# A change to a kernel

A Trainium2 kernel in Tile for eight cores. Each change is traced through the code before it is run; then its result is given, and at the end why.

## The inputs

From the reference program:

~~~python
D_MODEL = 1024
BATCH = 1
SEQ = 512
DEPTH = 1
GRID_W = 64
HEAD_DIM = 64
NA_HEADS = 8
NA_WIN_H = 8
NA_WIN_W = 16
GQA_HEADS = 8
GQA_KV_HEADS = 2
Q_BLOCK = 128
ROPE_THETA = 10000.0
PEER_HEADS = 8
PEER_NKEYS = 128
PEER_EXPERTS = PEER_NKEYS * PEER_NKEYS
PEER_QDIM = 256
PEER_HALF = PEER_QDIM // 2
PEER_TOPK = 16
PEER_CHUNK = 128
EPS = 1e-6
NA_WIDTH = NA_HEADS * HEAD_DIM
GQA_Q_WIDTH = GQA_HEADS * HEAD_DIM
GQA_KV_WIDTH = GQA_KV_HEADS * HEAD_DIM
IN_SPLITS = (NA_WIDTH, NA_WIDTH, NA_WIDTH, GQA_Q_WIDTH, GQA_KV_WIDTH, GQA_KV_WIDTH, D_MODEL, D_MODEL)
IN_WIDTH = sum(IN_SPLITS)
IN_SPLIT_POINTS = tuple(int(p) for p in np.cumsum(IN_SPLITS)[:-1])
kernel_name = "hybrid_natten_gqa_peer_encoder"
_drawn_inputs = setup_float32
def setup_float32(seed: int = 0) -> dict:
    key = jax.random.key(0)
    ks = jax.random.split(key, 16)
    f32 = jnp.float32
    nrm = lambda k, shape, scale: jax.random.normal(k, shape, f32) * scale
    return {
        "x": nrm(ks[0], (BATCH, SEQ, D_MODEL), 1.0),
        "norm1_g": 1.0 + nrm(ks[1], (DEPTH, D_MODEL), 0.1),
        "w_in": nrm(ks[2], (DEPTH, D_MODEL, IN_WIDTH), D_MODEL ** -0.5),
        "na_rpb": nrm(ks[3], (DEPTH, NA_HEADS, 2 * NA_WIN_H - 1, 2 * NA_WIN_W - 1), 0.5),
        "gqa_q_norm_g": 1.0 + nrm(ks[4], (DEPTH, HEAD_DIM), 0.1),
        "gqa_k_norm_g": 1.0 + nrm(ks[5], (DEPTH, HEAD_DIM), 0.1),
        "w_proj_a": nrm(ks[6], (DEPTH, NA_WIDTH, D_MODEL), NA_WIDTH ** -0.5),
        "w_proj_b": nrm(ks[7], (DEPTH, GQA_Q_WIDTH, D_MODEL), GQA_Q_WIDTH ** -0.5),
        "w_out": nrm(ks[8], (DEPTH, D_MODEL, D_MODEL), D_MODEL ** -0.5),
        "norm2_g": 1.0 + nrm(ks[9], (DEPTH, D_MODEL), 0.1),
        "peer_w_q": nrm(ks[10], (DEPTH, D_MODEL, PEER_HEADS * PEER_QDIM), D_MODEL ** -0.5),
        "peer_sub_keys": nrm(ks[11], (DEPTH, PEER_HEADS, 2, PEER_NKEYS, PEER_HALF), PEER_HALF ** -0.5),
        "peer_u": nrm(ks[12], (DEPTH, PEER_EXPERTS, D_MODEL), D_MODEL ** -0.5),
        "peer_v": nrm(ks[13], (DEPTH, PEER_EXPERTS, D_MODEL), PEER_HEADS ** -0.5),
        "norm_f_g": 1.0 + nrm(ks[14], (D_MODEL,), 0.1),
    }
def setup_float32(seed=0):
    import zlib
    import numpy as np
    out = dict(_drawn_inputs(seed))
    spreads = {}
    factors = {'gqa_q_norm_g': 4.656, 'gqa_k_norm_g': 4.395}
    for name, (base, spread) in spreads.items():
        noise = np.random.default_rng([zlib.crc32(name.encode()), seed]).standard_normal(out[name].shape)
        drawn = base * np.exp(spread * noise) if base else spread * noise
        out[name] = jnp.asarray(drawn.astype(out[name].dtype))
    for name, factor in factors.items():
        out[name] = (out[name] * factor).astype(out[name].dtype)
    return out
def setup_inputs():
    return {k: jnp.asarray(v).astype(jnp.bfloat16) for k, v in setup_float32(0).items()}
~~~

## The kernel

This version passes the check below. Parts that the changes do not touch are left out, as marked.

~~~python
import numpy as np
import ml_dtypes
from concourse import mybir
import concourse.bass as bass
from concourse.kernels.custom_comms.mesh import tile_mesh_alltoall_device, tile_mesh_allgather_device
BF = mybir.dt.bfloat16
F32 = mybir.dt.float32
U32 = mybir.dt.uint32
I32 = mybir.dt.int32
SYNC = mybir.DependencyInfo(mybir.DependencyClass.Sync, mybir.DependencyReason.DATA)
ALL = [list(range(8))]
A8 = ("core_a", "core_b", "hbm")
ACT = mybir.ActivationFunctionType
OP = mybir.AluOpType
AX = mybir.AxisListType
NEG = -1e30
EPS = 1e-6
def input_shard_spec():
    return {
        "peer_u": (None, A8, None),
        "peer_v": (None, A8, None),
        "na_rpb": (None, A8, None, None),
        "peer_w_q": (None, None, A8),
        "peer_sub_keys": (None, A8, None, None, None),
    }
def _tables():
# ... lines 27 to 34 left out
    q = np.arange(64)
    st = np.clip(q - 8, 0, 48)
    win = (q[None, :] >= st[:, None]) & (q[None, :] < st[:, None] + 16)
    msk = np.where(win, 0.0, NEG).astype(np.float32)
    msk = np.concatenate([msk, msk], 0)
    iota = np.broadcast_to(np.arange(128, dtype=np.float32), (128, 128))
    cb = np.concatenate([np.eye(128, dtype=np.float32), np.ones((128, 128), np.float32), iota, msk], 1)
    return np.ascontiguousarray(rope, dtype=np.float32), cb.astype(bf)
def kernel(tc, ins, outs):
    nc = tc.nc
    V, S, T, P = nc.vector, nc.scalar, nc.tensor, nc.gpsimd
    rope_np, cb_np = _tables()
    rope_d = nc.inline_tensor(rope_np, name="ropetab")
# ... lines 48 to 50 left out
    with (
        tc.sbuf_pool(name="sb", bufs=1) as sb,
        tc.psum_pool(name="ps", bufs=1) as ps,
        tc.tile_pool(name="dr", bufs=1, space=bass.MemoryType.DRAM) as dr,
        tc.manual_schedule(),
    ):
        esz = {BF: 2, F32: 4, U32: 4, I32: 4}
        MX = {}
# ... lines 59 to 61 left out
        def mk(name, shape, dt, reg, at=None):
            n = int(np.prod(shape[1:])) * esz[dt]
            n = (n + 31) // 32 * 32
            if at is None:
                at = cur[reg]
                cur[reg] += n
            MX[reg] = max(MX.get(reg, (0, '')), (at + n, name))
            return sb.tile(shape, dt, name=name, tag=name, offset=base[reg] + at)
        def tp(name):
            return ps.tile([128, 1024], BF, name=name, tag="tp", bufs=2)
        def mm(name):
            return ps.tile([128, 512], F32, name=name, tag="mm", bufs=6)
        def bcast(ap, shape):
            return ap.to_broadcast(shape)
        cb = mk("cb", [128, 448], BF, "k")
        ident, ones, iota, wmask = cb[:, 0:128], cb[:, 128:256], cb[:, 256:384], cb[:, 384:448]
        identf = mk("identf", [128, 128], F32, "k")
        onesf = mk("onesf", [128, 128], F32, "k")
        gro = mk("gro", [24, 128], BF, "k")
# ... lines 81 to 83 left out
        code = mk("code", [128, 80], U32, "k")
        keys = mk("keys", [128, 2, 128], BF, "k")
        KT = mk("KT", [128, 2, 128], BF, "k")
# ... lines 87 to 95 left out
        ropet = mk("ropet", [128, 2, 4, 64], F32, "a")
        gqk = mk("gqk", [128, 2, 64], BF, "a")
        ropeC = mk("ropeC", [128, 4, 2, 64], F32, "a")
        ropeS = mk("ropeS", [128, 4, 2, 64], F32, "a")
        T2 = mk("T2", [128, 14, 64], BF, "a")
        zrow = mk("zrow", [128, 128], BF, "a")
        wab = mk("wab", [128, 8, 1024], BF, "w")
        wout = mk("wout", [128, 8, 1024], BF, "w")
        un = [mk(f"un{i}", [128, 4, 1024], BF, "u") for i in range(4)]
        uT = sb.tile([128, 8, 2048], BF, name="uT", tag="uT", offset=base["t"])
        wq = mk("wq", [128, 8, 256], BF, "q")
        dum = mk("dum", [128, 8], F32, "k")
        epst = mk("epst", [128, 1], F32, "k")
        ones4 = mk("ones4", [128, 8], F32, "k")
        zd = dr.tile([15, 8192], BF, name="zd")
        xin = ins["x"][0].rearrange("(a p) d -> p a d", p=128)
        w_in = ins["w_in"][0].rearrange("(n p) c -> p n c", p=128)
        u_in = ins["peer_u"][0].rearrange("(i p) d -> p i d", p=128)
        v_in = ins["peer_v"][0].rearrange("(i p) d -> p i d", p=128)
        D = nc.sync.dma_start
        def wload(lo, n, off):
            D(out=wr[:, :, lo:lo + n], in_=w_in[:, :, bass.ds(off, n)])
        gains = [ins["norm1_g"][0], ins["norm2_g"][0], ins["norm_f_g"]]
        def gload(j):
            D(out=gro[j * 8:j * 8 + 8, :], in_=gains[j].rearrange("(n p) -> n p", p=128))
        D(out=x[:, 0, :], in_=xin[:, 0, :])
        D(out=cb[:], in_=cb_d[:, :])
        D(out=x[:, 1, :], in_=xin[:, 1, :])
# ... lines 124 to 128 left out
        wload(192, 64, kvo + 2048)
        P.memset(zrow[0:15, :], NEG)
        D(out=zrow[0:15, 48:79], in_=ins["na_rpb"][0, 0])
        wload(256, 64, kvo + 2176)
        wload(320, 64, pid * 64 + 1024)
        D(out=zd[:, :].rearrange("x (r s) -> x r s", s=128), in_=zrow[0:15, :].unsqueeze(1).to_broadcast([15, 64, 128]))
        D(out=ropet[:], in_=rope_d[:, :, :, :])
        D(out=gqk[:, 0, :], in_=ins["gqa_q_norm_g"][0:1, :].to_broadcast([128, 64]))
        D(out=gqk[:, 1, :], in_=ins["gqa_k_norm_g"][0:1, :].to_broadcast([128, 64]))
        wload(0, 64, pid * 64)
        wload(64, 64, pid * 64 + 512)
        for rr in range(2):
            D(
                out=T2[64 * rr:64 * rr + 64, :, :],
                in_=zd[1 - rr:15 - rr, 63:8191].rearrange("x (c s) -> c x s", s=127)[:, :, 0:64],
            )
        wload(384, 128, pid * 128 + 2304)
        wload(512, 128, pid * 128 + 3328)
        wo_in = ins["w_out"][0].rearrange("(n p) d -> p n d", p=128)
        D(out=wab[0:64], in_=ins["w_proj_a"][0].rearrange("(r p) d -> p r d", p=64))
        D(out=wab[64:128], in_=ins["w_proj_b"][0].rearrange("(r p) d -> p r d", p=64))
        D(out=xown[:], in_=ins["x"][0, bass.ds(pid * 64, 64), :])
        D(out=keys[:], in_=ins["peer_sub_keys"][0, 0].rearrange("p n c -> n p c"))
        D(out=wq[:], in_=ins["peer_w_q"][0].rearrange("(n p) c -> p n c", p=128))
        for j in range(2):
            D(out=wout[:, :, j * 512:(j + 1) * 512], in_=wo_in[:, :, j * 512:(j + 1) * 512])
        D(out=un[0][:], in_=u_in[:, 0:4, :])
        junk = mk("junk", [128, 512], BF, "k")
        V.memset(junk[:], 0.0)
        jn = [0]
        def warm(n):
            jn[0] += 1
            z = mm(f"warm{jn[0]}")
            for _ in range(n):
                T.matmul(z[:], lhsT=junk[:, 0:128], rhs=junk[:], start=True, stop=True)
# ... lines 164 to 186 left out
        def weave(main, fill):
            fill = list(fill)
            for m in main:
                m()
                if fill:
                    fill.pop(0)()
            for f in fill:
                f()
# ... lines 195 to 212 left out
        Rb = mk("Rb", [128, 512], F32, "a")
        for n in range(8):
            S.activation(whi[:, n, :], wr[:, n, 128:256], ACT.Copy, scale=g1f[:, n:n + 1])
        def wl(n):
            return lambda: V.scalar_tensor_tensor(wlo[:, n, :], wr[:, n, 128:256], g1f[:, n:n + 1], whi[:, n, :], OP.mult, OP.subtract)
        def xgs(n):
            return lambda: V.tensor_scalar(xgT[:, n, :], xT[:, n, :], g1f[:, n:n + 1], None, OP.mult)
# ... lines 220 to 226 left out
        CS = [128, 4, 64]
        for j in range(2):
            P.tensor_tensor(ropeC[:, :, j, :], ropet[:, 0], gqk[:, j, :].unsqueeze(1).to_broadcast(CS), OP.mult)
            gsw = gqk[:, j, :].rearrange("p (s h i) -> p s h i", s=2, h=2)
            for h in range(2):
                for s in range(2):
                    P.tensor_tensor(
                        ropeS[:, :, j, s * 32 + h * 16:s * 32 + h * 16 + 16],
                        ropet[:, 1, :, s * 32 + h * 16:s * 32 + h * 16 + 16],
                        gsw[:, s, 1 - h, :].unsqueeze(1).to_broadcast([128, 4, 16]), OP.mult)
        T2f = T2[:].rearrange("p x w -> p (x w)")
        Vt = mk("Vt", [128, 4, 128], BF, "a")
        qk32 = mk("qk32", [128, 4, 2, 64], F32, "a")
# ... lines 240 to 257 left out
                T.matmul(vps[:, ns], lhsT=xgT[:, n, ns], rhs=wr[:, n, 256:384], start=(n == 0), stop=(n == 7))
        for a in range(4):
            S.activation(Vt[:, a, :], vps[:, a * 128:(a + 1) * 128], ACT.Copy, scale=rstd[:, a:a + 1])
        qaT = mk("qaT", [64, 512], BF, "a")
        kaT = mk("kaT", [64, 512], BF, "a")
        send1 = mk("send1", [128, 8, 192], BF, "a")
        qn = mk("qn", [128, 8, 64], F32, "a", at=2048)
        t1 = mk("t1", [128, 8, 64], F32, "a", at=4096)
        t2 = mk("t2", [128, 8, 64], F32, "a", at=6144)
# ... lines 267 to 270 left out
        pq = mm("pqk")
# ... lines 272 to 295 left out
        X2 = mk("X2", [128, 4, 2, 64], BF, "a")
        X3 = mk("X3", [128, 4, 64], BF, "a")
        S.copy(X1[:, :, 0, :], r32[:, :, 0, :])
        V.tensor_copy(X2[:, :, 0, :], r32[:, :, 1, :])
        S.copy(X2[:, :, 1, :], r32[:, :, 1, :])
        V.tensor_tensor(X3[:], r32[:, :, 1, :], X2[:, :, 0, :], OP.subtract)
        V.tensor_tensor(X1[:, :, 1, :], r32[:, :, 0, :], X1[:, :, 0, :], OP.subtract)
        V.scalar_tensor_tensor(qaT[:], pq[0:64, :], 0.125, Rb[0:64, :], OP.mult, OP.mult)
        V.tensor_tensor(kaT[:], pq[64:128, :], Rb[64:128, :], OP.mult)
        X1T = mk("X1T", [128, 512], BF, "a")
        X2T = mk("X2T", [128, 512], BF, "a")
        X3T = mk("X3T", [64, 512], BF, "a")
        Pm = [mk(f"Pm{i}", [128, 4, 512], BF, "q", at=8192 + i * 4096) for i in range(2)]
        PT = [mk(f"PT{i}", [128, 4, 4, 128], BF, "a", at=8192 + i * 4096) for i in range(2)]
        nmx = mk("nmx", [128, 2, 4], F32, "k")
        nms = mk("nms", [128, 2, 4], F32, "k")
        sm = mk("sm", [128, 4, 2], F32, "k")
        yn = mk("yn", [128, 4, 128], BF, "a", at=26624)
        spt = {}
        def score(at, j):
            sp = spt[at, j] = mm(f"s{at}{j}")
            js = slice(j * 128, (j + 1) * 128)
            if at == 0:
                T.matmul(sp[:], lhsT=qaT[:, js], rhs=kaT[:], start=True, stop=False)
                T.matmul(sp[:], lhsT=ident, rhs=T2f[:, (6 - 2 * j) * 64:(14 - 2 * j) * 64], start=False, stop=True)
            else:
                T.matmul(sp[:], lhsT=X1T[:, js], rhs=X2T[:], start=True, stop=False)
                T.matmul(sp[:], lhsT=X1T[0:64, js], rhs=X3T[:], start=False, stop=True)
        def smax(at, j):
            V.tensor_reduce(nmx[:, at, j:j + 1], spt[at, j][:], AX.X, OP.max)
        def sexp(at, j):
            sc = 1.0 if at == 0 else 0.125
            V.tensor_scalar(nms[:, at, j:j + 1], nmx[:, at, j:j + 1], -sc, None, OP.mult)
            S.activation(Pm[at][:, j, :], spt[at, j][:], ACT.Exp, bias=nms[:, at, j:j + 1], scale=sc, accum_out=sm[:, j, at:at + 1])
        def ptr(at, jj, ev):
            t = tp(f"pt{at}{jj}")
            for j in range(2):
                for k in range(4):
                    T.transpose(t[:, (j * 4 + k) * 128:(j * 4 + k + 1) * 128], Pm[at][:, 2 * jj + j, k * 128:(k + 1) * 128], ident)
            ev(PT[at][:, 2 * jj:2 * jj + 2].rearrange("p j k q -> p (j k q)"), t[:])
        def av(at, py):
            for j in range(4):
                for k in range(4):
                    T.matmul(py[:, j * 64:j * 64 + 64], lhsT=PT[at][:, j, k, :], rhs=Vt[:, k, 64 - at * 64:128 - at * 64], start=(k == 0), stop=(k == 3))
        def norm_y(at, py):
            V.reciprocal(sm[:, :, at], sm[:, :, at])
            V.tensor_tensor(yn[:, :, at * 64:at * 64 + 64], py[:, 0:256].rearrange("p (j d) -> p j d", d=64),
                            sm[:, :, at:at + 1].to_broadcast([128, 4, 64]), OP.mult)
        uev = [0]
        def u_tile(i, eng):
            t = tp(f"ut{i}")
            for n in range(8):
                T.transpose(t[:, n * 128:(n + 1) * 128], un[i // 4][:, i % 4, n * 128:(n + 1) * 128], ident)
            (S.copy if eng else V.tensor_copy)(uT[:, :, i * 128:(i + 1) * 128], t[:].rearrange("p (n e) -> p n e", n=8))
        gt = [mk(f"gt{gi}", [128, 512], F32, "q", at=16384 + gi * 2048) for gi in range(2)]
        def gate_mm(gi):
            pg = mm(f"pg{gi}")
            for n in range(8):
                T.matmul(pg[:], lhsT=wr[:, n, 384 + gi * 128:512 + gi * 128], rhs=xgT[:, n, :], start=(n == 0), stop=(n == 7))
            return pg
        def gate_tanh(gi):
            S.activation(send1[:, :, 64 + gi * 64:128 + gi * 64], gt[gi][:].rearrange("p (s t) -> p s t", s=8), ACT.Tanh, scale=0.5)
        pg0 = gate_mm(0)
        gr0 = mk("gr0", [128, 512], F32, "q", at=20480)
        S.copy(gr0[:], pg0[:])
        P.tensor_tensor(gt[0][:], gr0[:], Rb[:], OP.mult)
        tx = tp("tx")
        ty = tp("ty")
        for a in range(4):
            T.transpose(tx[:, a * 128:(a + 1) * 128], X1[:, a].rearrange("p j d -> p (j d)"), ident)
        for a in range(4):
            T.transpose(tx[:, 512 + a * 128:512 + (a + 1) * 128], X2[:, a].rearrange("p j d -> p (j d)"), ident)
        for a in range(4):
            T.transpose(ty[0:64, a * 128:(a + 1) * 128], X3[:, a], ident)
        for j in range(4):
            score(0, j)
        smax(0, 0)
        smax(0, 1)
        sexp(0, 0)
        S.copy(X2T[:], tx[:, 512:1024])
        V.tensor_copy(X1T[:], tx[:, 0:512])
        V.tensor_copy(X3T[:], ty[0:64, 0:512])
        sexp(0, 1)
        smax(0, 2)
        smax(0, 3)
        sexp(0, 2)
        sexp(0, 3)
        score(1, 0)
        score(1, 1)
        smax(1, 0)
        score(1, 2)
        smax(1, 1)
        sexp(1, 0)
        sexp(1, 1)
        gate_tanh(0)
        ptr(0, 0, V.tensor_copy)
        score(1, 3)
        smax(1, 2)
        ptr(0, 1, V.tensor_copy)
        smax(1, 3)
        sexp(1, 2)
        sexp(1, 3)
        pg1 = gate_mm(1)
        ptr(1, 0, V.tensor_copy)
        ptr(1, 1, S.copy)
        V.tensor_tensor(gt[1][:], pg1[:], Rb[:], OP.mult)
        gate_tanh(1)
        py0 = mm("py0")
        av(0, py0)
        norm_y(0, py0)
        S.activation(dum[:], ones4[:], ACT.Sqrt)
        py1 = mm("py1")
        av(1, py1)
        norm_y(1, py1)
        t = tp("yt")
        for j in range(4):
            T.transpose(t[:, j * 128:(j + 1) * 128], yn[:, j, :], ident)
        sent = V.tensor_copy(send1[:, :, 0:64], t[:, 0:512].rearrange("p (s t) -> p s t", s=8))
        recv1 = mk("recv1", [128, 8, 192], BF, "a", at=4096)
        tile_mesh_alltoall_device(tc, recv1[:], send1[:], replica_groups=ALL)
        l1 = D(out=un[1][:], in_=u_in[:, 4:8, :])
        tc.add_manual_dep(l1.ins, sent.ins.name, SYNC, reason="load order")
        D(out=un[2][:], in_=u_in[:, 8:12, :])
        t = tp("xo")
        for n in range(8):
            T.transpose(t[:, n * 64:(n + 1) * 64], xown[:, n * 128:(n + 1) * 128], ident[0:64, 0:64])
        V.tensor_copy(xownT[:].rearrange("p n t -> p (n t)"), t[:, 0:512])
        t = tp("kt")
        for k in range(2):
            T.transpose(t[:, k * 128:(k + 1) * 128], keys[:, k, :], ident)
        S.copy(KT[:].rearrange("p k n -> p (k n)"), t[:, 0:256])
        for i in range(2):
            u_tile(i, i % 2)
        cur["a"] = 40960
        m1 = mk("m1", [128, 2, 256], F32, "a")
        m2 = mk("m2", [128, 2, 256], F32, "a")
        mT = mk("mT", [128, 8, 64], BF, "a")
        for h in range(2):
            pa, pb = mm(f"pa{h}"), mm(f"pb{h}")
            hs = slice(4 * h, 4 * h + 4)
            for n in range(4):
                for r in range(8):
                    for pz, lo in ((pa, 0), (pb, 64)):
                        T.matmul(pz[:, n * 64:(n + 1) * 64], lhsT=wab[lo:lo + 64, r, (4 * h + n) * 128:(4 * h + n + 1) * 128], rhs=recv1[lo:lo + 64, r, 0:64], start=(r == 0), stop=(r == 7))
            V.scalar_tensor_tensor(m1[:, h].rearrange("p (r t) -> p r t", r=4), recv1[:, hs, 64:128], 1.0, pa[:, 0:256].rearrange("p (r t) -> p r t", r=4), OP.add, OP.mult)
            V.scalar_tensor_tensor(m2[:, h].rearrange("p (r t) -> p r t", r=4), recv1[:, hs, 128:192], 1.0, pb[:, 0:256].rearrange("p (r t) -> p r t", r=4), OP.add, OP.mult)
            V.tensor_tensor(mT[:, hs].rearrange("p r t -> p (r t)"), m1[:, h], m2[:, h], OP.add)
        sqb = mk("sqb", [128, 8, 64], BF, "a")
        x1g = mk("x1g", [128, 8, 64], F32, "a")
        pss = mm("pss")
        for h in range(2):
            hs = slice(4 * h, 4 * h + 4)
# ... lines 448 to 468 left out
        tc.add_manual_dep(l2.ins, normed.ins.name, SYNC, reason="load order")
        for i in range(4, 10):
            u_tile(i, (i + 1) % 2)
        iotaF = mk("iotaF", [128, 128, 32], BF, "w", at=0)
        Aoh = mk("Aoh", [128, 128, 32], BF, "w", at=8192)
        Boh = mk("Boh", [128, 128, 32], BF, "w", at=16384)
        Aoh = [Aoh, mk("Aoh1", [128, 128, 32], BF, "q", at=24576)]
        Boh = [Boh, mk("Boh1", [128, 128, 32], BF, "w", at=24576)]
# ... lines 477 to 485 left out
        def rt(name, shape, dt):
            return mk(name, shape, dt, "a")
        a_c = cur["a"]
        cur["a"] = 24576
        rtt = {}
        for ch in range(2):
# ... lines 492 to 496 left out
        for ch in range(2):
# ... lines 498 to 506 left out
        FC = [(0, 32), (32, 16), (48, 16)]
        osend = [mk(f"osend{c}", [128, 8, 8, n], BF, "q", at=(0, 8192, 10240)[c]) for c, (_, n) in enumerate(FC)]
        pscs = {}
        def key_scores(ch):
            psc = pscs[ch] = mm(f"psc{ch}")
            for m in range(2):
                for p in range(2):
                    g = m * 2 + p
                    T.matmul(psc[:, g * 128:(g + 1) * 128], lhsT=qT[:, p, ch, m * 4:m * 4 + 4, :].rearrange("p r t -> p (r t)"), rhs=KT[:, p, :], start=True, stop=True)
        def top_keys(ch):
            d = rtt[ch]
            sc, tmp, v = d["sc"], d["tmp"], d["v16"]
            scf = sc[:].bitcast(F32)
            V.scalar_tensor_tensor(sc[:], pscs[ch][:].bitcast(U32).rearrange("p (g n) -> p g n", g=4), 0xFFFFFF80,
                                   iou[:].unsqueeze(1).to_broadcast([128, 4, 128]), OP.bitwise_and, OP.bitwise_or)
            for g in range(4):
                V.max(v[:, g, 0:8], scf[:, g, :])
            for g in range(4):
                V.match_replace(tmp[:, g, :], v[:, g, 0:8], scf[:, g, :], -3e38)
            for g in range(4):
                V.max(v[:, g, 8:16], tmp[:, g, :])
        def top_pairs(ch):
# ... lines 529 to 547 left out
            V.tensor_scalar(ab[:, :, 0, :], bu, 4, 15, OP.logical_shift_right, OP.bitwise_and)
            V.tensor_scalar(ab[:, :, 1, :], bu, 15, None, OP.bitwise_and)
            V.tensor_tensor(d["dif"][:], bs[:], bs[:, :, 0:1].to_broadcast([128, 2, 16]), OP.subtract)
            V.tensor_copy(d["abf"][:], ab[:].rearrange("p m q k -> p (m q) k"))
            S.activation(th[:], d["dif"][:], ACT.Tanh, scale=0.5)
            oh, pr = d["oh"], d["pr"]
            V.tensor_tensor(oh[:], d["abf"][:].rearrange("p g k -> p (g k)").unsqueeze(2).to_broadcast([128, 64, 16]), iota[:, 0:16].unsqueeze(1).to_broadcast([128, 64, 16]), OP.is_equal)
            V.tensor_tensor(pr[:].rearrange("p (g k) a -> p g k a", g=4), oh[:].rearrange("p (g k) a -> p g k a", g=4),
                            d["if16"][:].unsqueeze(2).to_broadcast([128, 4, 16, 16]), OP.mult)
# ... lines 557 to 562 left out
            V.tensor_reduce(d["z"][:, :, 0], th[:], AX.X, OP.add)
            V.tensor_tensor(d["ij"][:].rearrange("p g k -> p (g k)"), pr[:, :, 0], pr[:, :, 1], OP.add)
            V.reciprocal(d["z"][:, :, 0], d["z"][:, :, 0])
            V.tensor_tensor(d["gg"][:], th[:], d["z"][:].to_broadcast([128, 2, 16]), OP.mult)
        def send_idx(ch):
            d = rtt[ch]
            t = tp(f"ix{ch}")
            for q in range(3):
                for m in range(2):
                    src = d["gg"][:, m, :] if q == 2 else d["ij"][:, m * 2 + q, :]
                    T.transpose(t[0:16, (q * 2 + m) * 128:(q * 2 + m + 1) * 128], src, ident)
            V.tensor_copy(d["snd"][:], t[0:16, 0:768].rearrange("p (q s t) -> p s q t", q=3, s=8))
            tile_mesh_alltoall_device(tc, d["idx"][:].rearrange("p q t -> p (q t)"), d["snd"][:].rearrange("p s q t -> p s (q t)"), "R k S f -> S (R k) f", replica_groups=ALL)
        gs = [mk(f"gsend{c}", [128, 8, 16, 32], BF, "q", at=c * 8192) for c in range(2)]
        gr = [mk(f"grecv{c}", [128, 8, 16, 32], BF, "q", at=16384 + c * 8192) for c in range(2)]
        def onehots(ch):
            sh = [128, 128, 32]
            idx = rtt[ch]["idx"]
            V.tensor_tensor(Aoh[ch][:], iotaF[:], idx[:, 0, :].unsqueeze(1).to_broadcast(sh), OP.is_equal)
            V.tensor_tensor(Boh[ch][:], iotaF[:], idx[:, 1, :].unsqueeze(1).to_broadcast(sh), OP.is_equal)
            V.tensor_tensor(Boh[ch][:], Boh[ch][:], idx[:, 2, :].unsqueeze(1).to_broadcast(sh), OP.mult)
        def build_mm(ch, b):
            pg = mm(f"pG{ch}{b}")
            for k in range(4):
                tt = b * 4 + k
                T.matmul(pg[:, k * 128:(k + 1) * 128], lhsT=Boh[ch][:, :, tt], rhs=Aoh[ch][:, :, tt], start=True, stop=True)
            S.copy(
                gs[ch][:].rearrange("p s i t -> p (s i) t")[:, :, b * 4:(b + 1) * 4], pg[:].rearrange("p (t i) -> p i t", t=4))
        def send_g(ch):
            tile_mesh_alltoall_device(tc, gr[ch][:].rearrange("p r i t -> p r (i t)"), gs[ch][:].rearrange("p s i t -> p s (i t)"), replica_groups=ALL)
        def act_tiles(lo, hi):
            for i in range(lo, hi):
                pz = mm(f"pact{i}")
                for n in range(8):
                    T.matmul(pz[:].rearrange("p (r t) -> p r t", r=8), lhsT=uT[:, n, i * 128:(i + 1) * 128], rhs=xg[:, :, n, :], start=(n == 0), stop=(n == 7))
                S.activation(act[:, i, :], pz[:], ACT.Gelu)
# ... lines 599 to 610 left out
        def gate_act(ch):
            h = hid[ch]
            for q in range(4):
                ob = h[:, q * 4:q * 4 + 4, :]
                a_ = act[:, q * 4:q * 4 + 4, :].rearrange("p i (r t) -> p i r t", r=8)
                g_ = gr[ch][:, :, q * 4:q * 4 + 4, :].rearrange("p r i t -> p i r t")
                if ch == 0:
                    V.tensor_tensor(ob.rearrange("p i (r t) -> p i r t", r=8), a_[:, :, :, 0:32], g_, OP.mult)
                else:
                    for w in range(2):
                        V.tensor_tensor(ob[:, :, w * 128:(w + 1) * 128].rearrange("p i (r t) -> p i r t", r=8),
                                        a_[:, :, :, 32 + 16 * w:48 + 16 * w], g_[:, :, :, 16 * w:16 * w + 16], OP.mult)
        def experts(c, b, between={}):
            n = FC[c][1]
            w = 8 * n
            nb = 512 // w
            po = mm(f"po{c}{b}")
            for nn in range(nb):
                dd = b * nb + nn
                if nn in between:
                    between[nn]()
                for i in range(16):
                    rhs = hid[0][:, i, :] if c == 0 else hid[1][:, i, (c - 1) * 128:c * 128]
                    T.matmul(po[:, nn * w:(nn + 1) * w], lhsT=vt[i // 4][:, i % 4, dd * 128:(dd + 1) * 128], rhs=rhs, start=(i == 0), stop=(i == 15))
            (V.tensor_copy if b % 2 == 0 else S.copy)(
                osend[c][:, :, b * nb:(b + 1) * nb, :], po[:].rearrange("p (n s t) -> p s n t", n=nb, s=8))
        def send_o(c):
            tile_mesh_alltoall_device(tc, orv[c][:], osend[c][:].rearrange("p s n t -> p s (n t)"), replica_groups=ALL)
        def fin_sum(c):
            f = fin[c]
            off, n = FC[c]
            pr = mm(f"pred{c}")
            for r in range(8):
                T.matmul(pr[:, 0:8 * n], lhsT=ident, rhs=orv[c][:, r, :], start=(r == 0), stop=(r == 7))
            V.tensor_tensor(f["x2"][:], pr[:, 0:8 * n].rearrange("p (n t) -> p n t", n=8), x1T[:, :, off:off + n], OP.add)
            S.activation(f["sq"][:], f["x2"][:], ACT.Square)
            V.tensor_tensor(f["x2g"][:], f["x2"][:], gff.unsqueeze(2).to_broadcast([128, 8, n]), OP.mult)
        def fin_norm(c):
            f = fin[c]
            n = FC[c][1]
            p2 = mm(f"pf{c}")
            for k in range(8):
                T.matmul(p2[:, 0:n], lhsT=ones, rhs=f["sq"][:, k, :], start=(k == 0), stop=(k == 7))
            S.activation(f["rs"][:], p2[:, 0:n], ACT.Sqrt, bias=epst[:], scale=1.0 / 1024)
            V.reciprocal(f["rs"][:], f["rs"][:])
            V.tensor_tensor(f["yl"][:], f["x2g"][:], f["rs"][:].unsqueeze(1).to_broadcast([128, 8, n]), OP.mult)
        def fin_out(c):
            f = fin[c]
            t = tp(f"yt{c}")
            for n in range(8):
                if c == 0:
                    q, nn = n // 2, n % 2
                    T.transpose(t[q * 32:(q + 1) * 32, nn * 128:(nn + 1) * 128], f["yl"][:, n, :], ident, tile_position=(0, q * 32))
                else:
                    T.transpose(t[0:16, n * 128:(n + 1) * 128], f["yl"][:, n, :], ident)
            if c == 0:
                V.tensor_copy(f["ys"][:], t[:, 0:256])
            else:
                V.tensor_copy(f["ys"][:], t[0:16, :])
        def gather_out(c):
            off = FC[c][0]
            tile_mesh_allgather_device(tc, yr[c][:], fin[c]["ys"][:], "R P F -> S P R F", replica_groups=ALL)
            if c == 0:
                ov = outs[0][0].rearrange("(r c t) (q f) -> c q t r f", c=2, t=32, q=4)
                for q in range(4):
                    D(out=ov[0, q], in_=yr[0][q * 32:(q + 1) * 32])
            else:
                D(out=outs[0][0].rearrange("(r t) d -> t r d", r=8)[off:off + 16], in_=yr[c][:])
        key_scores(0)
        key_scores(1)
        top_keys(0)
        top_pairs(0)
        act_tiles(0, 1)
        u_tile(10, 1)
        act_tiles(1, 2)
        u_tile(11, 1)
        act_tiles(2, 4)
        send_idx(0)
        top_keys(1)
        top_pairs(1)
        u_tile(12, 1)
        act_tiles(4, 5)
        u_tile(13, 1)
        act_tiles(5, 6)
        u_tile(14, 1)
        act_tiles(6, 7)
        u_tile(15, 1)
        act_tiles(7, 8)
        send_idx(1)
        onehots(0)
        onehots(1)
        act_tiles(8, 11)
        for b in range(3):
            build_mm(0, b)
        act_tiles(11, 12)
# ... lines 706 to 708 left out
        for b in range(6, 8):
            build_mm(0, b)
        send_g(0)
        cur["u"] = 0
        vt = [mk(f"vt{i}", [128, 4, 1024], BF, "u") for i in range(4)]
        for i in range(4):
            D(out=vt[i][:], in_=v_in[:, 4 * i:4 * i + 4, :])
# ... lines 716 to 722 left out
        send_g(1)
        gate_act(0)
        for b in range(4):
            experts(0, b)
        send_o(0)
        gate_act(1)
        experts(1, 0)
        fin_sum(0)
        experts(1, 1, {2: lambda: fin_norm(0)})
        send_o(1)
        experts(2, 0, {1: lambda: fin_out(0)})
        gather_out(0)
        fin_sum(1)
        experts(2, 1, {1: lambda: fin_norm(1), 3: lambda: fin_out(1)})
        send_o(2)
        gather_out(1)
        fin_sum(2)
        fin_norm(2)
        fin_out(2)
        gather_out(2)
~~~

## The check

Each version is built for the chip and then run in the instruction-level simulator with its race detector on. The run must end, and the outputs must be finite and agree with the reference within bounds. A version can fail by a data race, a semaphore race, a deadlock, NaN or inf, wrong values, a read of memory that it has not written, or a refusal by the build. The simulator fills memory that was never written with NaN and refuses most reads of bytes that still belong to an earlier tile. Tile gives a tile its slot at its first write; tiles of one tag take their slots in the order in which the code first writes them, while other ready work may be reordered; a deadlock over slots is found when the kernel is built. The race detector takes semaphore waits and drains, with what follows from them, as order. Queue order serves between TensorE's matmuls and transposes, except in the row-tile case below; on another engine it does not order a compute instruction's write after an earlier compute instruction's read, whatever the distance. It also counts as data races, when nothing orders them, two engines on one PSUM bank and 32-partition quadrant, reads included; two matmuls from different row tiles of one tiling mode into one bank and quadrant; and two Pool instructions in which different Q7 cores both read or both write the same 16 partitions, the cores being counted from each operand's start partition. A wait on an engine's compute instruction covers its earlier compute instructions. Most reads of SBUF or PSUM bytes last written under another tensor's name are refused, padding included.

## Change 1, to the kernel above

~~~diff
--- before.py
+++ after.py
@@ -36,9 +36,10 @@
     st = np.clip(q - 8, 0, 48)
     win = (q[None, :] >= st[:, None]) & (q[None, :] < st[:, None] + 16)
     msk = np.where(win, 0.0, NEG).astype(np.float32)
-    msk = np.concatenate([msk, msk], 0)
+    msk = np.concatenate([msk[::-1], msk[::-1]], 0)
+    xch = np.kron(np.eye(2, dtype=np.float32), np.eye(64, dtype=np.float32)[::-1])
     iota = np.broadcast_to(np.arange(128, dtype=np.float32), (128, 128))
-    cb = np.concatenate([np.eye(128, dtype=np.float32), np.ones((128, 128), np.float32), iota, msk], 1)
+    cb = np.concatenate([np.eye(128, dtype=np.float32), np.ones((128, 128), np.float32), iota, msk, xch], 1)
     return np.ascontiguousarray(rope, dtype=np.float32), cb.astype(bf)
 def kernel(tc, ins, outs):
     nc = tc.nc
@@ -73,8 +74,8 @@
             return ps.tile([128, 512], F32, name=name, tag="mm", bufs=6)
         def bcast(ap, shape):
             return ap.to_broadcast(shape)
-        cb = mk("cb", [128, 448], BF, "k")
-        ident, ones, iota, wmask = cb[:, 0:128], cb[:, 128:256], cb[:, 256:384], cb[:, 384:448]
+        cb = mk("cb", [128, 576], BF, "k")
+        ident, ones, iota, wmask, xchg = cb[:, 0:128], cb[:, 128:256], cb[:, 256:384], cb[:, 384:448], cb[:, 448:576]
         identf = mk("identf", [128, 128], F32, "k")
         onesf = mk("onesf", [128, 128], F32, "k")
         gro = mk("gro", [24, 128], BF, "k")
@@ -107,7 +108,7 @@
         dum = mk("dum", [128, 8], F32, "k")
         epst = mk("epst", [128, 1], F32, "k")
         ones4 = mk("ones4", [128, 8], F32, "k")
-        zd = dr.tile([15, 8192], BF, name="zd")
+        zd = dr.tile([15, 128], BF, name="zd")
         xin = ins["x"][0].rearrange("(a p) d -> p a d", p=128)
         w_in = ins["w_in"][0].rearrange("(n p) c -> p n c", p=128)
         u_in = ins["peer_u"][0].rearrange("(i p) d -> p i d", p=128)
@@ -129,19 +130,17 @@
         wload(192, 64, kvo + 2048)
         P.memset(zrow[0:15, :], NEG)
         D(out=zrow[0:15, 48:79], in_=ins["na_rpb"][0, 0])
+        D(out=ropet[:], in_=rope_d[:, :, :, :])
+        for j, g in enumerate(("gqa_q_norm_g", "gqa_k_norm_g")):
+            D(out=gqk[:, j, :], in_=ins[g][0:1, :].to_broadcast([128, 64]))
+        D(out=zd[:, :], in_=zrow[0:15, :])
         wload(256, 64, kvo + 2176)
         wload(320, 64, pid * 64 + 1024)
-        D(out=zd[:, :].rearrange("x (r s) -> x r s", s=128), in_=zrow[0:15, :].unsqueeze(1).to_broadcast([15, 64, 128]))
-        D(out=ropet[:], in_=rope_d[:, :, :, :])
-        D(out=gqk[:, 0, :], in_=ins["gqa_q_norm_g"][0:1, :].to_broadcast([128, 64]))
-        D(out=gqk[:, 1, :], in_=ins["gqa_k_norm_g"][0:1, :].to_broadcast([128, 64]))
         wload(0, 64, pid * 64)
         wload(64, 64, pid * 64 + 512)
         for rr in range(2):
-            D(
-                out=T2[64 * rr:64 * rr + 64, :, :],
-                in_=zd[1 - rr:15 - rr, 63:8191].rearrange("x (c s) -> c x s", s=127)[:, :, 0:64],
-            )
+            z0 = zd[1 - rr:15 - rr, :]
+            D(out=T2[64 * rr:64 * rr + 64, :, :], in_=bass.AP(z0.tensor, z0.offset, [[1, 64], [128, 14], [1, 64]]))
         wload(384, 128, pid * 128 + 2304)
         wload(512, 128, pid * 128 + 3328)
         wo_in = ins["w_out"][0].rearrange("(n p) d -> p n d", p=128)
@@ -152,7 +151,6 @@
         D(out=wq[:], in_=ins["peer_w_q"][0].rearrange("(n p) c -> p n c", p=128))
         for j in range(2):
             D(out=wout[:, :, j * 512:(j + 1) * 512], in_=wo_in[:, :, j * 512:(j + 1) * 512])
-        D(out=un[0][:], in_=u_in[:, 0:4, :])
         junk = mk("junk", [128, 512], BF, "k")
         V.memset(junk[:], 0.0)
         jn = [0]
@@ -227,13 +225,12 @@
         CS = [128, 4, 64]
         for j in range(2):
             P.tensor_tensor(ropeC[:, :, j, :], ropet[:, 0], gqk[:, j, :].unsqueeze(1).to_broadcast(CS), OP.mult)
-            gsw = gqk[:, j, :].rearrange("p (s h i) -> p s h i", s=2, h=2)
-            for h in range(2):
-                for s in range(2):
-                    P.tensor_tensor(
-                        ropeS[:, :, j, s * 32 + h * 16:s * 32 + h * 16 + 16],
-                        ropet[:, 1, :, s * 32 + h * 16:s * 32 + h * 16 + 16],
-                        gsw[:, s, 1 - h, :].unsqueeze(1).to_broadcast([128, 4, 16]), OP.mult)
+        for h in range(2):
+            for j in range(2):
+                P.tensor_tensor(
+                    ropeS[:, :, j, :].rearrange("p a (s h i) -> p a s h i", s=2, h=2)[:, :, :, h, :],
+                    ropet[:, 1].rearrange("p a (s h i) -> p a s h i", s=2, h=2)[:, :, :, h, :],
+                    gqk[:, j, :].rearrange("p (s h i) -> p s h i", s=2, h=2)[:, :, 1 - h, :].unsqueeze(1).to_broadcast([128, 4, 2, 16]), OP.mult)
         T2f = T2[:].rearrange("p x w -> p (x w)")
         Vt = mk("Vt", [128, 4, 128], BF, "a")
         qk32 = mk("qk32", [128, 4, 2, 64], F32, "a")
@@ -258,9 +255,10 @@
                 T.matmul(vps[:, ns], lhsT=xgT[:, n, ns], rhs=wr[:, n, 256:384], start=(n == 0), stop=(n == 7))
         for a in range(4):
             S.activation(Vt[:, a, :], vps[:, a * 128:(a + 1) * 128], ACT.Copy, scale=rstd[:, a:a + 1])
-        qaT = mk("qaT", [64, 512], BF, "a")
-        kaT = mk("kaT", [64, 512], BF, "a")
-        send1 = mk("send1", [128, 8, 192], BF, "a")
+        qkaT = mk("qkaT", [128, 2, 512], BF, "a")
+        qaT, kaT = qkaT[64:128, 0, :], qkaT[64:128, 1, :]
+        sendA = mk("sendA", [128, 8, 128], BF, "a")
+        sendB = mk("sendB", [128, 8, 64], BF, "a")
         qn = mk("qn", [128, 8, 64], F32, "a", at=2048)
         t1 = mk("t1", [128, 8, 64], F32, "a", at=4096)
         t2 = mk("t2", [128, 8, 64], F32, "a", at=6144)
@@ -300,8 +298,8 @@
         S.copy(X2[:, :, 1, :], r32[:, :, 1, :])
         V.tensor_tensor(X3[:], r32[:, :, 1, :], X2[:, :, 0, :], OP.subtract)
         V.tensor_tensor(X1[:, :, 1, :], r32[:, :, 0, :], X1[:, :, 0, :], OP.subtract)
-        V.scalar_tensor_tensor(qaT[:], pq[0:64, :], 0.125, Rb[0:64, :], OP.mult, OP.mult)
-        V.tensor_tensor(kaT[:], pq[64:128, :], Rb[64:128, :], OP.mult)
+        V.scalar_tensor_tensor(qaT, pq[0:64, :], 0.125, Rb[0:64, :], OP.mult, OP.mult)
+        V.tensor_tensor(kaT, pq[64:128, :], Rb[64:128, :], OP.mult)
         X1T = mk("X1T", [128, 512], BF, "a")
         X2T = mk("X2T", [128, 512], BF, "a")
         X3T = mk("X3T", [64, 512], BF, "a")
@@ -312,15 +310,14 @@
         sm = mk("sm", [128, 4, 2], F32, "k")
         yn = mk("yn", [128, 4, 128], BF, "a", at=26624)
         spt = {}
-        def score(at, j):
-            sp = spt[at, j] = mm(f"s{at}{j}")
+        def scores(j):
+            sa, sg = mm(f"s0{j}"), mm(f"s1{j}")
+            spt[0, j], spt[1, j] = sa, sg
             js = slice(j * 128, (j + 1) * 128)
-            if at == 0:
-                T.matmul(sp[:], lhsT=qaT[:, js], rhs=kaT[:], start=True, stop=False)
-                T.matmul(sp[:], lhsT=ident, rhs=T2f[:, (6 - 2 * j) * 64:(14 - 2 * j) * 64], start=False, stop=True)
-            else:
-                T.matmul(sp[:], lhsT=X1T[:, js], rhs=X2T[:], start=True, stop=False)
-                T.matmul(sp[:], lhsT=X1T[0:64, js], rhs=X3T[:], start=False, stop=True)
+            T.matmul(sa[:], lhsT=qaT[:, js], rhs=kaT, start=True, stop=False)
+            T.matmul(sg[:], lhsT=X1T[0:64, js], rhs=X3T[:], start=True, stop=False)
+            T.matmul(sa[:], lhsT=xchg, rhs=T2f[:, (6 - 2 * j) * 64:(14 - 2 * j) * 64], start=False, stop=True)
+            T.matmul(sg[:], lhsT=X1T[:, js], rhs=X2T[:], start=False, stop=True)
         def smax(at, j):
             V.tensor_reduce(nmx[:, at, j:j + 1], spt[at, j][:], AX.X, OP.max)
         def sexp(at, j):
@@ -354,68 +351,69 @@
                 T.matmul(pg[:], lhsT=wr[:, n, 384 + gi * 128:512 + gi * 128], rhs=xgT[:, n, :], start=(n == 0), stop=(n == 7))
             return pg
         def gate_tanh(gi):
-            S.activation(send1[:, :, 64 + gi * 64:128 + gi * 64], gt[gi][:].rearrange("p (s t) -> p s t", s=8), ACT.Tanh, scale=0.5)
-        pg0 = gate_mm(0)
-        gr0 = mk("gr0", [128, 512], F32, "q", at=20480)
-        S.copy(gr0[:], pg0[:])
-        P.tensor_tensor(gt[0][:], gr0[:], Rb[:], OP.mult)
+            S.activation(sendB[:] if gi else sendA[:, :, 64:128], gt[gi][:].rearrange("p (s t) -> p s t", s=8), ACT.Tanh, scale=0.5)
         tx = tp("tx")
         ty = tp("ty")
         for a in range(4):
             T.transpose(tx[:, a * 128:(a + 1) * 128], X1[:, a].rearrange("p j d -> p (j d)"), ident)
         for a in range(4):
-            T.transpose(tx[:, 512 + a * 128:512 + (a + 1) * 128], X2[:, a].rearrange("p j d -> p (j d)"), ident)
-        for a in range(4):
-            T.transpose(ty[0:64, a * 128:(a + 1) * 128], X3[:, a], ident)
-        for j in range(4):
-            score(0, j)
+            T.transpose(ty[:, a * 128:(a + 1) * 128], X2[:, a].rearrange("p j d -> p (j d)"), ident)
+        for a in range(4):
+            T.transpose(ty[0:64, 512 + a * 128:512 + (a + 1) * 128], X3[:, a], ident)
+        V.tensor_copy(X1T[:], tx[:, 0:512])
+        S.copy(X2T[:], ty[:, 0:512])
+        S.copy(X3T[:], ty[0:64, 512:1024])
+        V.scalar_tensor_tensor(qaT, pq[0:64, :], 0.125, Rb[0:64, :], OP.mult, OP.mult)
+        V.tensor_tensor(kaT, pq[64:128, :], Rb[64:128, :], OP.mult)
+        scores(0)
+        scores(1)
         smax(0, 0)
+        smax(1, 0)
+        sexp(0, 0)
         smax(0, 1)
-        sexp(0, 0)
-        S.copy(X2T[:], tx[:, 512:1024])
-        V.tensor_copy(X1T[:], tx[:, 0:512])
-        V.tensor_copy(X3T[:], ty[0:64, 0:512])
+        sexp(1, 0)
+        smax(1, 1)
         sexp(0, 1)
+        pg0 = gate_mm(0)
+        scores(2)
         smax(0, 2)
+        sexp(1, 1)
+        smax(1, 2)
+        sexp(0, 2)
+        V.tensor_tensor(gt[0][:], pg0[:], Rb[:], OP.mult)
+        sexp(1, 2)
+        scores(3)
+        ptr(0, 0, V.tensor_copy)
         smax(0, 3)
-        sexp(0, 2)
+        smax(1, 3)
         sexp(0, 3)
-        score(1, 0)
-        score(1, 1)
-        smax(1, 0)
-        score(1, 2)
-        smax(1, 1)
-        sexp(1, 0)
-        sexp(1, 1)
+        sexp(1, 3)
+        ptr(1, 0, V.tensor_copy)
         gate_tanh(0)
-        ptr(0, 0, V.tensor_copy)
-        score(1, 3)
-        smax(1, 2)
         ptr(0, 1, V.tensor_copy)
-        smax(1, 3)
-        sexp(1, 2)
-        sexp(1, 3)
-        pg1 = gate_mm(1)
-        ptr(1, 0, V.tensor_copy)
         ptr(1, 1, S.copy)
-        V.tensor_tensor(gt[1][:], pg1[:], Rb[:], OP.mult)
-        gate_tanh(1)
         py0 = mm("py0")
         av(0, py0)
-        norm_y(0, py0)
-        S.activation(dum[:], ones4[:], ACT.Sqrt)
         py1 = mm("py1")
         av(1, py1)
+        norm_y(0, py0)
         norm_y(1, py1)
         t = tp("yt")
         for j in range(4):
             T.transpose(t[:, j * 128:(j + 1) * 128], yn[:, j, :], ident)
-        sent = V.tensor_copy(send1[:, :, 0:64], t[:, 0:512].rearrange("p (s t) -> p s t", s=8))
-        recv1 = mk("recv1", [128, 8, 192], BF, "a", at=4096)
-        tile_mesh_alltoall_device(tc, recv1[:], send1[:], replica_groups=ALL)
-        l1 = D(out=un[1][:], in_=u_in[:, 4:8, :])
+        sent = V.tensor_copy(sendA[:, :, 0:64], t[:, 0:512].rearrange("p (s t) -> p s t", s=8))
+        recvA = mk("recvA", [128, 8, 128], BF, "a", at=4096)
+        recvB = mk("recvB", [128, 8, 64], BF, "a", at=6144)
+        tile_mesh_alltoall_device(tc, recvA[:], sendA[:], replica_groups=ALL)
+        l1 = D(out=un[0][:], in_=u_in[:, 0:4, :])
         tc.add_manual_dep(l1.ins, sent.ins.name, SYNC, reason="load order")
-        D(out=un[2][:], in_=u_in[:, 8:12, :])
+        for i in range(1, 3):
+            D(out=un[i][:], in_=u_in[:, 4 * i:4 * i + 4, :])
+        pg1 = gate_mm(1)
+        V.tensor_tensor(gt[1][:], pg1[:], Rb[:], OP.mult)
+        gate_tanh(1)
+        tile_mesh_alltoall_device(tc, recvB[:], sendB[:], replica_groups=ALL)
+        S.activation(dum[:], ones4[:], ACT.Sqrt)
         t = tp("xo")
         for n in range(8):
             T.transpose(t[:, n * 64:(n + 1) * 64], xown[:, n * 128:(n + 1) * 128], ident[0:64, 0:64])
@@ -424,8 +422,7 @@
         for k in range(2):
             T.transpose(t[:, k * 128:(k + 1) * 128], keys[:, k, :], ident)
         S.copy(KT[:].rearrange("p k n -> p (k n)"), t[:, 0:256])
-        for i in range(2):
-            u_tile(i, i % 2)
+        u_tile(0, 0)
         cur["a"] = 40960
         m1 = mk("m1", [128, 2, 256], F32, "a")
         m2 = mk("m2", [128, 2, 256], F32, "a")
@@ -436,10 +433,11 @@
             for n in range(4):
                 for r in range(8):
                     for pz, lo in ((pa, 0), (pb, 64)):
-                        T.matmul(pz[:, n * 64:(n + 1) * 64], lhsT=wab[lo:lo + 64, r, (4 * h + n) * 128:(4 * h + n + 1) * 128], rhs=recv1[lo:lo + 64, r, 0:64], start=(r == 0), stop=(r == 7))
-            V.scalar_tensor_tensor(m1[:, h].rearrange("p (r t) -> p r t", r=4), recv1[:, hs, 64:128], 1.0, pa[:, 0:256].rearrange("p (r t) -> p r t", r=4), OP.add, OP.mult)
-            V.scalar_tensor_tensor(m2[:, h].rearrange("p (r t) -> p r t", r=4), recv1[:, hs, 128:192], 1.0, pb[:, 0:256].rearrange("p (r t) -> p r t", r=4), OP.add, OP.mult)
+                        T.matmul(pz[:, n * 64:(n + 1) * 64], lhsT=wab[lo:lo + 64, r, (4 * h + n) * 128:(4 * h + n + 1) * 128], rhs=recvA[lo:lo + 64, r, 0:64], start=(r == 0), stop=(r == 7))
+            V.scalar_tensor_tensor(m1[:, h].rearrange("p (r t) -> p r t", r=4), recvA[:, hs, 64:128], 1.0, pa[:, 0:256].rearrange("p (r t) -> p r t", r=4), OP.add, OP.mult)
+            V.scalar_tensor_tensor(m2[:, h].rearrange("p (r t) -> p r t", r=4), recvB[:, hs, :], 1.0, pb[:, 0:256].rearrange("p (r t) -> p r t", r=4), OP.add, OP.mult)
             V.tensor_tensor(mT[:, hs].rearrange("p r t -> p (r t)"), m1[:, h], m2[:, h], OP.add)
+        u_tile(1, 1)
         sqb = mk("sqb", [128, 8, 64], BF, "a")
         x1g = mk("x1g", [128, 8, 64], F32, "a")
         pss = mm("pss")
@@ -549,7 +547,12 @@
             V.tensor_scalar(ab[:, :, 1, :], bu, 15, None, OP.bitwise_and)
             V.tensor_tensor(d["dif"][:], bs[:], bs[:, :, 0:1].to_broadcast([128, 2, 16]), OP.subtract)
             V.tensor_copy(d["abf"][:], ab[:].rearrange("p m q k -> p (m q) k"))
-            S.activation(th[:], d["dif"][:], ACT.Tanh, scale=0.5)
+        def pairs_tanh(ch):
+            d = rtt[ch]
+            S.activation(d["th"][:], d["dif"][:], ACT.Tanh, scale=0.5)
+        def decode(ch):
+            d = rtt[ch]
+            bs, ab, th, dn = d["bs"], d["ab"], d["th"], d["dn"]
             oh, pr = d["oh"], d["pr"]
             V.tensor_tensor(oh[:], d["abf"][:].rearrange("p g k -> p (g k)").unsqueeze(2).to_broadcast([128, 64, 16]), iota[:, 0:16].unsqueeze(1).to_broadcast([128, 64, 16]), OP.is_equal)
             V.tensor_tensor(pr[:].rearrange("p (g k) a -> p g k a", g=4), oh[:].rearrange("p (g k) a -> p g k a", g=4),
@@ -564,7 +567,7 @@
             V.tensor_tensor(d["ij"][:].rearrange("p g k -> p (g k)"), pr[:, :, 0], pr[:, :, 1], OP.add)
             V.reciprocal(d["z"][:, :, 0], d["z"][:, :, 0])
             V.tensor_tensor(d["gg"][:], th[:], d["z"][:].to_broadcast([128, 2, 16]), OP.mult)
-        def send_idx(ch):
+        def idx_out(ch):
             d = rtt[ch]
             t = tp(f"ix{ch}")
             for q in range(3):
@@ -572,15 +575,17 @@
                     src = d["gg"][:, m, :] if q == 2 else d["ij"][:, m * 2 + q, :]
                     T.transpose(t[0:16, (q * 2 + m) * 128:(q * 2 + m + 1) * 128], src, ident)
             V.tensor_copy(d["snd"][:], t[0:16, 0:768].rearrange("p (q s t) -> p s q t", q=3, s=8))
+        def send_idx(ch):
+            d = rtt[ch]
             tile_mesh_alltoall_device(tc, d["idx"][:].rearrange("p q t -> p (q t)"), d["snd"][:].rearrange("p s q t -> p s (q t)"), "R k S f -> S (R k) f", replica_groups=ALL)
         gs = [mk(f"gsend{c}", [128, 8, 16, 32], BF, "q", at=c * 8192) for c in range(2)]
         gr = [mk(f"grecv{c}", [128, 8, 16, 32], BF, "q", at=16384 + c * 8192) for c in range(2)]
-        def onehots(ch):
+        def onehot_a(ch):
+            V.tensor_tensor(Aoh[ch][:], iotaF[:], rtt[ch]["idx"][:, 0, :].unsqueeze(1).to_broadcast([128, 128, 32]), OP.is_equal)
+        def onehot_b(ch):
             sh = [128, 128, 32]
-            idx = rtt[ch]["idx"]
-            V.tensor_tensor(Aoh[ch][:], iotaF[:], idx[:, 0, :].unsqueeze(1).to_broadcast(sh), OP.is_equal)
-            V.tensor_tensor(Boh[ch][:], iotaF[:], idx[:, 1, :].unsqueeze(1).to_broadcast(sh), OP.is_equal)
-            V.tensor_tensor(Boh[ch][:], Boh[ch][:], idx[:, 2, :].unsqueeze(1).to_broadcast(sh), OP.mult)
+            V.tensor_tensor(Boh[ch][:], iotaF[:], rtt[ch]["idx"][:, 1, :].unsqueeze(1).to_broadcast(sh), OP.is_equal)
+            V.tensor_tensor(Boh[ch][:], Boh[ch][:], rtt[ch]["idx"][:, 2, :].unsqueeze(1).to_broadcast(sh), OP.mult)
         def build_mm(ch, b):
             pg = mm(f"pG{ch}{b}")
             for k in range(4):
@@ -620,20 +625,17 @@
                     for w in range(2):
                         V.tensor_tensor(ob[:, :, w * 128:(w + 1) * 128].rearrange("p i (r t) -> p i r t", r=8),
                                         a_[:, :, :, 32 + 16 * w:48 + 16 * w], g_[:, :, :, 16 * w:16 * w + 16], OP.mult)
-        def experts(c, b, between={}):
+        def experts(c, lo, hi, ev, between={}):
             n = FC[c][1]
             w = 8 * n
-            nb = 512 // w
-            po = mm(f"po{c}{b}")
-            for nn in range(nb):
-                dd = b * nb + nn
-                if nn in between:
-                    between[nn]()
+            po = mm(f"po{c}{lo}")
+            for dd in range(lo, hi):
+                if dd in between:
+                    between[dd]()
                 for i in range(16):
                     rhs = hid[0][:, i, :] if c == 0 else hid[1][:, i, (c - 1) * 128:c * 128]
-                    T.matmul(po[:, nn * w:(nn + 1) * w], lhsT=vt[i // 4][:, i % 4, dd * 128:(dd + 1) * 128], rhs=rhs, start=(i == 0), stop=(i == 15))
-            (V.tensor_copy if b % 2 == 0 else S.copy)(
-                osend[c][:, :, b * nb:(b + 1) * nb, :], po[:].rearrange("p (n s t) -> p s n t", n=nb, s=8))
+                    T.matmul(po[:, (dd - lo) * w:(dd - lo + 1) * w], lhsT=vt[i // 4][:, i % 4, dd * 128:(dd + 1) * 128], rhs=rhs, start=(i == 0), stop=(i == 15))
+            ev(osend[c][:, :, lo:hi, :], po[:, 0:(hi - lo) * w].rearrange("p (n s t) -> p s n t", n=hi - lo, s=8))
         def send_o(c):
             tile_mesh_alltoall_device(tc, orv[c][:], osend[c][:].rearrange("p s n t -> p s (n t)"), replica_groups=ALL)
         def fin_sum(c):
@@ -656,17 +658,18 @@
             V.tensor_tensor(f["yl"][:], f["x2g"][:], f["rs"][:].unsqueeze(1).to_broadcast([128, 8, n]), OP.mult)
         def fin_out(c):
             f = fin[c]
-            t = tp(f"yt{c}")
-            for n in range(8):
-                if c == 0:
+            if c == 0:
+                t = tp(f"yt{c}")
+                for n in range(8):
                     q, nn = n // 2, n % 2
                     T.transpose(t[q * 32:(q + 1) * 32, nn * 128:(nn + 1) * 128], f["yl"][:, n, :], ident, tile_position=(0, q * 32))
-                else:
-                    T.transpose(t[0:16, n * 128:(n + 1) * 128], f["yl"][:, n, :], ident)
-            if c == 0:
                 V.tensor_copy(f["ys"][:], t[:, 0:256])
             else:
-                V.tensor_copy(f["ys"][:], t[0:16, :])
+                for h, ev in ((0, S.copy), (1, V.tensor_copy)):
+                    t = tp(f"yt{c}{h}")
+                    for n in range(4):
+                        T.transpose(t[0:16, n * 128:(n + 1) * 128], f["yl"][:, 4 * h + n, :], ident)
+                    ev(f["ys"][:, h * 512:(h + 1) * 512], t[0:16, 0:512])
         def gather_out(c):
             off = FC[c][0]
             tile_mesh_allgather_device(tc, yr[c][:], fin[c]["ys"][:], "R P F -> S P R F", replica_groups=ALL)
@@ -676,6 +679,7 @@
                     D(out=ov[0, q], in_=yr[0][q * 32:(q + 1) * 32])
             else:
                 D(out=outs[0][0].rearrange("(r t) d -> t r d", r=8)[off:off + 16], in_=yr[c][:])
+        VC, SC = V.tensor_copy, S.copy
         key_scores(0)
         key_scores(1)
         top_keys(0)
@@ -683,8 +687,11 @@
         act_tiles(0, 1)
         u_tile(10, 1)
         act_tiles(1, 2)
+        pairs_tanh(0)
+        decode(0)
         u_tile(11, 1)
         act_tiles(2, 4)
+        idx_out(0)
         send_idx(0)
         top_keys(1)
         top_pairs(1)
@@ -694,12 +701,15 @@
         act_tiles(5, 6)
         u_tile(14, 1)
         act_tiles(6, 7)
+        pairs_tanh(1)
+        decode(1)
         u_tile(15, 1)
-        act_tiles(7, 8)
+        onehot_a(0)
+        act_tiles(7, 9)
+        idx_out(1)
         send_idx(1)
-        onehots(0)
-        onehots(1)
-        act_tiles(8, 11)
+        onehot_b(0)
+        act_tiles(9, 11)
         for b in range(3):
             build_mm(0, b)
         act_tiles(11, 12)
@@ -709,6 +719,8 @@
         for b in range(6, 8):
             build_mm(0, b)
         send_g(0)
+        onehot_a(1)
+        onehot_b(1)
         cur["u"] = 0
         vt = [mk(f"vt{i}", [128, 4, 1024], BF, "u") for i in range(4)]
         for i in range(4):
@@ -723,20 +735,23 @@
         send_g(1)
         gate_act(0)
         for b in range(4):
-            experts(0, b)
+            experts(0, 2 * b, 2 * b + 2, (VC, SC)[b % 2])
         send_o(0)
         gate_act(1)
-        experts(1, 0)
+        experts(1, 0, 4, VC)
         fin_sum(0)
-        experts(1, 1, {2: lambda: fin_norm(0)})
+        experts(1, 4, 8, SC, {6: lambda: fin_norm(0)})
         send_o(1)
-        experts(2, 0, {1: lambda: fin_out(0)})
+        experts(2, 0, 4, VC, {1: lambda: fin_out(0)})
         gather_out(0)
         fin_sum(1)
-        experts(2, 1, {1: lambda: fin_norm(1), 3: lambda: fin_out(1)})
+        experts(2, 4, 6, SC, {5: lambda: fin_norm(1)})
+        experts(2, 6, 8, VC, {7: lambda: fin_out(1)})
         send_o(2)
         gather_out(1)
         fin_sum(2)
+        warm(2)
         fin_norm(2)
+        warm(4)
         fin_out(2)
         gather_out(2)
~~~

### Trace

1. The diff in order.
- `_tables`: mask rows reversed per 64, new `xch`, `cb` 448 to 576 columns (+256 B in region "k").
- `zd` shrinks to [15,128]; the `T2` load uses a hand-built `bass.AP`; rope loads move earlier.
- The early `un[0]` load is removed; it comes back behind `l1`.
- `ropeS` built by four Pool products instead of eight.
- `qaT`/`kaT` become partitions 64:128 of `qkaT`; `send1` splits into `sendA`, `sendB`.
- `scores(j)` writes two "mm" banks; the operand pair is written twice; `tx`/`ty` layout changes; the softmax sequence is reordered; `gr0` goes.
- `gate_mm(1)` moves behind the first all-to-all; `recvA`/`recvB` replace `recv1`; `u_tile(1)` moves.
- `top_pairs`, `send_idx`, `onehots` are split and reordered.
- `experts` takes `lo, hi, ev`; `fin_out` splits for c>0; `warm(2)`, `warm(4)` added at the tail.

2. Does the new `T2` hold the same bias? The old source is offset 63+127c+s in rows of period 128, hence z[63-c+s]. The new one, `[[1, 64], [128, 14], [1, 64]]`, gives T2[p,x,w]=z[p+w]. With p=63-c these agree, so each 64-row half is reversed. First: p=w=0 reads z[0]. Middle: p=31, w=32 reads z[63], the zero displacement, inside columns 48:79. Last: 63+63=126, inside 128. Rows are 1..14 for rr=0 and 0..13 for rr=1, inside 15. The mask rows are reversed in the same halves. `xch` is block-diagonal with two reversed identities, so `lhsT=xchg` gives output row m the T2 row 63-m of its half. NEG times 0 stays finite. The values agree.

3. Who orders the raw-AP read of `zd`? Its writer is `D(out=zd[:, :], in_=zrow[0:15, :])`, earlier in the code, and the AP carries `z0.tensor` and `z0.offset`, the same tensor handle and starting element. The Trainium skill says two DMAs on one queue are not ordered, so a completion wait is needed; it comes from dependency tracking on that tensor. The printed lines name the right tensor and range, and no untracked address appears. The SBUF side steps partitions in dim 0 only. This stays the least conventional access of the change.

4. Rope products: out, ropet and gain are all [128,4,2,16], three free dimensions, with the half `h` paired to gain half `1-h` as before. All start at partition 0, so every Q7 core keeps its own 16 partitions. Both h and j loops together cover all 64 columns.

5. Storage in "a": `qaT`+`kaT`+`send1` took 1024+1024+3072=5120 B; `qkaT`+`sendA`+`sendB` take 2048+2048+1024=5120 B. Later offsets do not shift. `recvA` 4096..6144 and `recvB` 6144..7168 cover exactly the old `recv1`.

6. Are operands and row tiles legal in `scores`? `qaT` and `kaT` both start at 64; the unwritten lower half of `qkaT` is never read. The K=64 matmul from row tile 64 opens `sa`; the one from row tile 0 opens `sg`: two tiles, two banks. Each is finished by a 128-row matmul, another tiling mode, so within one call of `scores` no pair of row tiles of one mode shares a bank. Each opener has `start=True` over all 512 columns and 128 partitions, so it overwrites everything the second adds to. The sum for `sg` is still hi·lo plus X1T·X2T.

7. Does the second operand pair break anything? `qaT` from `pq[0:64, :]` and `kaT` from `pq[64:128, :]` recompute the same values from unchanged inputs. `pq` only stays live longer, and no printed "mm" tile is allocated before the second pair. All four writes precede `scores(0)` in code, so its matmuls depend on the last writer.

8. `ty` now holds X2 in columns 0:512 on 128 partitions and X3 in 512:1024 on 0:64. Both readers are ScalarE; `tx` is read by VectorE in the other bank. The X3 columns read, `ty[0:64, 512:1024]`, are all written by the four transposes.

9. Can the six "mm" slots lock up? First writes go s00, s10, s01, s11, pg0, s02: six. Then s12 can take s00, freed by `sexp(0, 0)`, whose VectorE input precedes `smax(0, 2)`. s03 can take s10, freed by `sexp(1, 0)`; s13 can take s01, freed by `sexp(0, 1)`. py0 can take s11, freed by `sexp(1, 1)`; py1 and pg1 have pg0, freed by the `gt[0]` product, and s02, freed by `sexp(0, 2)`. No release stands behind its own waiter on an engine queue. Each `ptr` comes after the exps of its two j values.

10. `gate_mm(1)` now reads `wr`, `xgT` and then `Rb` after `PT[1]`, `yn` and the recvA writes. Could those overlay its operands? `PT[0]` at 8192 was already written before the old `pg1`, and `Rb` was read after both PT tiles. The placements of `wr` and `xgT` are left out, so `PT[1]` at 12288, `yn` at 26624 and `recvA` at 4096 cannot be checked exactly against them. No printed line shows an overlap.

11. The second all-to-all sends only `sendB`, written by `gate_tanh(1)` just before. `sendA` gets columns 64:128 from `gate_tanh(0)` and 0:64 from `sent`, both before its exchange. `un[0]` is loaded before `u_tile(0, 0)` and `un[1]`, `un[2]` follow it, with no printed earlier reader.

12. Routing: `pairs_tanh` reads `dif` from `top_pairs` and precedes `decode`; `idx_out` precedes `send_idx`. The entries "bs", "ab", "dn" come from left-out lines. `onehot_a(0)` waits for the exchange of `send_idx(0)`, issued long before; that exchange needs no later VectorE work. `onehot_a(1)` reads `iotaF` at "w" 0 and writes `Aoh1` at "q" 24576..32768; `send_g(0)` fills `gr[0]` at 16384..24576, disjoint. `gr[1]` overlays `Aoh1` only at `send_g(1)`, as its order requires.

13. Experts: c=0 runs (0,2)…(6,8), width 256, 512 columns. c=1 runs (0,4),(4,8), width 128. c=2 runs (0,4),(4,6),(6,8); the short ones evacuate 256 columns. All eight blocks are covered once. Absolute key 6 equals old b=1, nn=2; keys 5 and 7 match old 1 and 3. `fin_norm(1)` comes before `fin_out(1)`, whose halves fill `ys` columns 0:512 and 512:1024 from separate banks.

14. `warm` at the tail reads `junk`, memset under its own name, into a tile nobody reads; matmuls follow queue order.

15. No fault follows from the printed lines. The riskiest accesses are the hand-built `zd` read, closed by `z0.tensor` and the 126 bound, and the late `gate_mm(1)`, whose operand placement is not shown. The forecast is a pass, with some remaining chance of a stale overlay read or a missed DRAM dependency.

Verdict before the run: it passes the check (chance of passing: 77 in 100).

### Result

The version passed the check.

## Why change 1 passed

A near version read memory that it had not written, or went out of bounds:

~~~text
concourse.bass_interp.WorkerFailure: Worker process crashed during simulation: 1 (exit code 1), 2 (exit code 1), 3 (exit code 1), 4 (exit code 1), 5 (exit code 1), 6 (exit code 1), 7 (exit code 1), 8 (exit code 1)
Worker 1 raised RuntimeError: Attempt to read data for sbuf tensor uT_136 (id: 36) accessed memory that's potentially conflicting with
- sqj_186 (line 70, id: 43)
(The other workers' errors are in this exception's `raised`, and on stderr.)
~~~

From that version to this one:

~~~diff
--- before.py
+++ after.py
@@ -438,4 +438,5 @@
             V.scalar_tensor_tensor(m2[:, h].rearrange("p (r t) -> p r t", r=4), recvB[:, hs, :], 1.0, pb[:, 0:256].rearrange("p (r t) -> p r t", r=4), OP.add, OP.mult)
             V.tensor_tensor(mT[:, hs].rearrange("p r t -> p (r t)"), m1[:, h], m2[:, h], OP.add)
+        u_tile(1, 1)
         sqb = mk("sqb", [128, 8, 64], BF, "a")
         x1g = mk("x1g", [128, 8, 64], F32, "a")
~~~

The change could most easily have broken at `u_tile`. The call for tiles 0 and 1 became `u_tile(0, 0)`, and the second tile has its own later line, `u_tile(1, 1)`, after the `mT` sums. `uT` is one tile of 2048 columns, and `u_tile(i, eng)` is the only printed writer of its columns `i * 128:(i + 1) * 128`. `act_tiles` reads `uT[:, n, i * 128:(i + 1) * 128]` for every i, among them i=1 in `act_tiles(1, 2)`.

The near version differs by that one line only. Columns 128:256 of `uT` were then never written under that name, while bytes of theirs had been used by another tile, `sqj`. The message fits this: a read of `uT_136` "potentially conflicting with" `sqj_186`. The reader is likely the matmul of `act_tiles(1, 2)`; the message names tensors, not the instruction.

The deciding rule is the check's: most reads of SBUF or PSUM bytes last written under another tensor's name are refused. With `u_tile(1, 1)` present, the copy overwrites those bytes as `uT` before the matmul. In the kernel before the change, `for i in range(2): u_tile(i, i % 2)` did this. The `un[0]` load that feeds tile 1 is now `l1` itself, made to wait for `sent`, but it still comes before both calls.

On a chip. No chip run of this version is shown, and a pass in the simulator leaves that open.

The trace in hindsight. The pass was forecast, but no step closed the risk the near run exposes. Step 1 notes that `u_tile(1)` moves and step 11 treats the `un[0]` load before `u_tile(0, 0)`; neither asks who writes `uT` columns 128:256. Step 15 names the `zd` read and the late `gate_mm(1)` instead. Steps 10 and 12 rested on left-out placements and entries.

Step 1 is false in one place: the `un[0]` load does not come back "behind `l1`"; it is `l1`, and it waits for `sent`. Step 6 holds: two row tiles open two banks, over 512 columns and 128 partitions. Recounted and right: 5120 B in step 5, six slots in step 9, index 126 in step 2.

The result settles step 10's overlay doubt and step 3's `zd` ordering for the simulator only.

To carry over. When a loop that fills slices of one tile is split into separate calls, list every slice index the readers use and find its writer; a dropped index leaves bytes of an earlier tile to be read.
